# A change to a kernel

A Trainium2 kernel in raw Bass. Each change is traced through the code before it is run; then its result is given, and at the end why.

## The inputs

From the reference program:

~~~python
D_MODEL = 1024
BATCH = 1
SEQ = 256
DEPTH = 1
CTX_LEN = 256
GRID_W = 64
D_MIX = D_MODEL
HEAD_DIM = 64
D_POOL = D_MIX // 4
D_RWKV = (D_MIX - D_POOL) // 2
D_HGRN = D_MIX - D_POOL - D_RWKV
POOL_WINDOWS = (2, 4, 8, 16)
N_POOL_GROUPS = len(POOL_WINDOWS)
POOL_GROUP = D_POOL // N_POOL_GROUPS
H_RWKV = D_RWKV // HEAD_DIM
H_HGRN = D_HGRN // HEAD_DIM
LORA_W = 64
LORA_A = 64
N_DIR = 2
HGRN_CHUNK = 32
D_RWKV_IN = 3 * D_RWKV + N_DIR * (LORA_W + LORA_A)
D_IN = D_POOL + D_RWKV_IN + 2 * D_HGRN + N_DIR * D_HGRN + D_MIX
ALPHA = float((2 * DEPTH) ** 0.25)
BETA = float((8 * DEPTH) ** -0.25)
LN_EPS = 1e-5
GN_EPS = 64e-5
RMS_EPS = 1e-6
DEPTH_2 = 2
SB_HEADS = 8
FOX_HEADS = 8
DSA_HEADS = 8
DSA_KV_HEADS = 2
DSA_GROUP = DSA_HEADS // DSA_KV_HEADS
IDX_HEADS = 4
IDX_DIM = 64
BRANCH_WIDTH = SB_HEADS * HEAD_DIM
N_BRANCH = 3
D_FF = 4 * D_MODEL
ROPE_THETA = 500000.0
ROT_DIM = HEAD_DIM // 4
Q_BLOCK = 128
TOPK_MAX = 256
NORM_EPS = 1e-6
COL_TOTAL = sum(COL_SIZES)
def setup_inputs(seed=0):
    out = dict(first_inputs(seed))
    for name, value in second_inputs(seed + 1).items():
        if name != "x":
            out[name + "_2"] = value
    return out
def setup_inputs(seed=0):
    import zlib
    import numpy as np
    out = dict(_drawn_inputs(seed))
    spreads = {}
    factors = {'rwkv_a0': 4.52,
     'rwkv_gn_g': 3.821,
     'rwkv_gn_b': 5.895,
     'hgrn_norm_g': 3.7,
     'g_final_2': 7.443,
     'pool_scale': 3.165}
    for name, (base, spread) in spreads.items():
        noise = np.random.default_rng([zlib.crc32(name.encode()), seed]).standard_normal(out[name].shape)
        drawn = base * np.exp(spread * noise) if base else spread * noise
        out[name] = jnp.asarray(drawn.astype(out[name].dtype))
    for name, factor in factors.items():
        out[name] = (out[name] * factor).astype(out[name].dtype)
    return out
~~~

## The kernel

This version passes the check below. Parts that the changes do not touch are left out, as marked.

~~~python
from contextlib import ExitStack
import numpy as np
import concourse.bass as bass
from concourse import mybir
F32 = mybir.dt.float32
I32 = mybir.dt.int32
ALU = mybir.AluOpType
ACT = mybir.ActivationFunctionType
AX = mybir.AxisListType.X
P = 128
D = 1024
KT = D // P
T = 256
HALF = 64
MODC = 3 * D
N_RW = 384
JT = N_RW // P
D_IN = 4224
COLS2 = 7244
FF = 4 * D
LAYERS = 2
HEADS = 8
LN_EPS, GN_EPS, RMS_EPS, NORM_EPS = 1e-5, 64e-5, 1e-6, 1e-6
ALPHA = float(2 ** 0.25)
DECAY = float(np.exp(-0.5))
NEG = -1e38
TOPK = 64
TAKEN = -3e38
SLOTS = 3
NB = 8
CONST = {}
FIRST_CONST = 3 * P
def constants():
    parts, layer_parts = [], []
    def put(name, a, to=parts):
        CONST[name] = (sum(p.shape[1] for p in to), a.shape[1], to is layer_parts)
        to.append(np.asarray(a, np.float32))
# ... lines 38 to 43 left out
        up = (r // (2 * b) == c // (2 * b)) & (r // b % 2 == 0) & (c // b % 2 == 1)
# ... lines 45 to 49 left out
    for g, win in enumerate((2, 4, 8, 16)):
# ... lines 51 to 53 left out
        a = (row[:, None] == row[None, :]) & (x[:, None] >= lo[None, :]) & (x[:, None] <= hi[None, :])
        put(f"pool{g}", a / (hi - lo + 1)[None, :] - (r == c))
    s = np.concatenate([np.arange(P), np.arange(T)])[None, :]
    t = np.concatenate([np.arange(P)[:, None].repeat(P, 1), P + np.arange(P)[:, None].repeat(T, 1)], 1)
    put("strict", s < t, layer_parts)
    put("unstrict", s >= t, layer_parts)
    put("causal", np.where(s <= t, 0.0, NEG), layer_parts)
    put("keep", (np.arange(2 * T) % P != 0)[None, :].repeat(P, 0))
    k, m = r % HALF, c % HALF
    same = r // HALF == c // HALF
    put("rot", np.where(same & (m < 8) & (k == m + 8), -1.0, np.where(same & (m >= 8) & (m < 16) & (k == m - 8), 1.0, 0.0)),
        layer_parts)
    ch = np.arange(P) % HALF
    inv = np.float32(500000.0) ** (-(np.arange(0, 16, 2, dtype=np.float32)) / np.float32(16))
    put("freq", np.where(ch < 16, inv[ch % 8], 0.0)[:, None])
    return np.concatenate(parts, 1), np.concatenate(layer_parts, 1)
N_CONST, N_CONST2 = [x.shape[1] for x in constants()]
STACK_A = [("mod_b", 24), ("rwkv_w0", 6), ("rwkv_a0", 6), ("rwkv_k_k", 3), ("rwkv_k_a", 3), ("rwkv_r_k", 6),
           ("rwkv_gn_g", 3), ("rwkv_gn_b", 3), ("hgrn_lb_logits", 6), ("hgrn_norm_g", 3), ("pool_scale", 2),
           ("ln_g", 8), ("ln_b", 8), ("rwkv_shift", 33)]
STACK_B = [("g_mix_2", 16), ("g_mlp_2", 16), ("g_final_2", 8)]
ROWS_A = sum(n for _, n in STACK_A)
ROWS_B = sum(n for _, n in STACK_B)
COL = {}
for _n, (_name, _rows) in enumerate(STACK_A + STACK_B):
    COL[_name] = sum(n for _, n in (STACK_A + STACK_B)[:_n])
def rows_of(w, k0, k1, c0, c1):
    return w[k0 * P:k1 * P, c0:c1].rearrange("(k p) n -> p k n", p=P)
FIRST = ([("mod_w", 512 * n, 512 * n + 512) for n in range(6)]
# ... lines 83 to 85 left out
LAYER_IN = [[(0, 3080, 512)],
# ... lines 87 to 90 left out
N_IN = len(LAYER_IN)
LAYER_CHUNKS = N_IN + 3 + 2 + 8 + 8
assert LAYER_CHUNKS % SLOTS == 0
PIECES = [1] * len(FIRST) + [len(x) for x in LAYER_IN] + [1] * (LAYER_CHUNKS - N_IN)
def landed(n):
    return 16 * sum(PIECES[m] for m in range(n % SLOTS, n + 1, SLOTS))
SLOT_PER_LAYER = [16 * sum(PIECES[len(FIRST) + i] for i in range(LAYER_CHUNKS) if (len(FIRST) + i) % SLOTS == s)
                  for s in range(SLOTS)]
class Banks:
    def __init__(self, sem, name, plan, loops=0, first=0, banks=NB):
        self.plan, self.loops, self.first, self.banks = plan, loops, first, banks
        self.filled = sem(name + "_filled")
        self.emptied = {"A": sem(name + "_emptied_act"), "D": sem(name + "_emptied_dve")}
        self.at = {g: k for k, (g, _) in enumerate(plan) if g}
        self.n_filled = sum(1 for g, _ in plan if g)
        self.n_emptied = {e: sum(1 for g, x in plan if g and x == e) for e in "AD"}
        assert not loops or len(plan) % banks == 0
    def bank(self, g):
        return self.first + self.at[g] % self.banks
    def _full(self, g):
        return sum(1 for x, _ in self.plan[:self.at[g] + 1] if x)
    def _empty(self, g):
        e = self.plan[self.at[g]][1]
        return e, sum(1 for x, y in self.plan[:self.at[g] + 1] if x and y == e)
    def start(self, eng, which):
        if self.loops:
            sem, n = (self.filled, self.n_filled) if which == "P" else (self.emptied[which], self.n_emptied[which])
            eng.sem_inc(sem, n)
    def wait_filled(self, eng, g, it=0, before=0):
        n = self._full(g) + (0 if before or not self.loops else self.n_filled)
        eng.wait_ge(self.filled, it * self.n_filled + n)
    def wait_emptied(self, eng, g, it=0, before=0):
        e, n = self._empty(g)
        n += 0 if before or not self.loops else self.n_emptied[e]
        eng.wait_ge(self.emptied[e], it * self.n_emptied[e] + n)
    def wait_free(self, pe, g, it=0):
        k, before = self.at[g] - self.banks, 0
        while k < 0 or not self.plan[k][0]:
            if k < 0:
                if not self.loops or before:
                    return
                k, before = k + len(self.plan), 1
            else:
                k -= self.banks
        self.wait_emptied(pe, self.plan[k][0], it, before)
    def wait_all(self, eng):
        for e in "AD":
            if self.n_emptied[e]:
                eng.wait_ge(self.emptied[e], self.n_emptied[e] * (self.loops + 1 if self.loops else 1))
R_STEPS, H_STEPS = 13, 11
TURN = "RHHRHRHRHRHRHRHRHRHRHRRR"
def interleave(rwkv, hgrn):
    assert TURN.count("R") == R_STEPS and TURN.count("H") == H_STEPS
    for x in TURN:
        next(rwkv if x == "R" else hgrn)
    assert next(rwkv, None) is None and next(hgrn, None) is None
def padded(plan, banks=NB):
    return plan + [(None, None)] * (-len(plan) % banks)
PLAN_SETUP = ([("colsC", "D")] + [(f"mod{n}", "A") for n in range(4)] + [(f"xr{g}", "D") for g in range(4)]
              + [(f"mod{n}", "A") for n in range(4, 6)]
              + [("colsA", "D"), ("colsB", "D"), ("modT", "D")] + [(f"xt{k}", "A") for k in range(KT)]
              + [(f"fh{t}", "A") for t in range(12)] + [(f"u{t}", "D") for t in range(11)]
              + [("pv0", "D"), ("pv1", "D")] + [(f"g{n}", "A") for n in range(4)]
              + [(f"pool{n}", "A") for n in range(2)] + [(f"pmix{n}", "D") for n in range(2)])
H_BANKS, R_BANKS = 3, 5
PLAN_HGRN = padded([x for d in range(2) for x in
                    [(f"itok{d}", "A")] + [(f"diag{h}{d}", "D") for h in range(2)]
                    + [(f"lev{l}{h}{d}", "D") for l in range(7) for h in range(2)]
                    + [(f"cross{h}{d}", "A") for h in range(2)] + [ (f"ktok{d}", "A"), (f"state{d}", "D"), (f"o{d}", "D")]], H_BANKS)
PLAN_LORA = [(f"{x}{d}{j}", "A") for d in range(2) for j in range(JT) for x in ("w", "a")]
def plan_rwkv(d):
    p = [(f"kk{d}", "A"), (f"bonus{d}", "D"), (f"ktok{d}", "A"), (f"btok{d}", "A"), (f"vtok{d}", "A")]
    p += [(f"{x}{g}{d}", "D") for x in ("lbT", "lb", "lk", "ak", "ab") for g in range(2)]
    for l in range(1, 7):
        p += [(f"w{l}{g}{d}", "A") for g in range(2)]
        for g in range(2):
            p += [(f"x{l}{g}{d}", "D")] + ([(f"xt{l}{g}{d}", "D")] if l < 6 else [])
    for c in range(4):
        p += [(f"rhs{c}{d}", "A"), (f"u{c}{d}", "A")] + ([(f"y{c}{d}", "D")] if c >= 2 else [])
        p += [(f"s{c}{d}", "D")] if c < 3 else []
    return p
PLAN_RWKV = padded(plan_rwkv(0) + plan_rwkv(1), R_BANKS)
PLAN_READ = ([(f"ysum{n}", "D") for n in range(2)] + [(f"osq{n}", "A") for n in range(2)]
             + [(f"yvar{n}", "A") for n in range(2)] + [(f"wo{k}", "D") for k in range(KT)] + [("lnsum", "D"), ("lnvar", "A")])
DOTS = ((0, (0, 1, 2, 3)), (1, (0, 1)), (1, (2, 3)))
STEPS = [("B", h) for h in range(HEADS)] + [("A", h) for h in range(HEADS)] + [("C", h) for h in range(HEADS)]
def plan_layer():
# ... lines 178 to 191 left out
    p += [(f"br{b}{n}", "D") for b in range(3) for n in range(4)] + [(f"out{n}", "D") for n in range(4)] + [("ss2", "A")]
    p += [(f"up{n}", "A") for n in range(16)] + [(f"dn{n}", "D") for n in range(8)]
    return padded(p)
PLAN_LAYER = plan_layer()
PLAN_END = [("ssf", "A")] + [(f"fin{m}{n}", "A") for m in range(2) for n in range(2)]
def build(nc, a, out, first=True, second=True, dump=None):
    ctx = ExitStack()
    with ctx:
        sems = {}
        def sem(name):
            if name not in sems:
                sems[name] = ctx.enter_context(nc.semaphore(name))
            return sems[name]
        arena = ctx.enter_context(nc.sbuf_tensor("arena", [P, 207 * 256], F32))
        top = [0]
        def take(n, shape=None):
            v = arena[:, top[0]:top[0] + n]
            top[0] += n
            assert top[0] <= 207 * 256, top[0]
            if shape:
                names = "abcd"[:len(shape)]
                v = v.rearrange("p (" + " ".join(names) + ") -> p " + " ".join(names),
                                **{x: s for x, s in zip(names, shape)})
            return v
        psum = ctx.enter_context(nc.psum_tensor("psum", [P, NB, 512], F32))
# ... lines 217 to 224 left out
        EPS = [LN_EPS, GN_EPS, RMS_EPS, 1e-12]
        base = top[0]
        def eps(x):
            return epsc[:, EPS.index(x):EPS.index(x) + 1]
        def cst(name):
            o, n, of_layers = CONST[name]
            return (const2 if of_layers else const)[:, o:o + n]
        def cst_int(name):
            return cst(name).bitcast(I32)
        def col(name, n=0):
            return cols[:, COL[name] + n:COL[name] + n + 1]
# ... lines 236 to 258 left out
        sa = take(12 * 512, (2, 6, 512))
        lq, lk, li, pi, se = take(T), take(512), take(512), take(512), take(512)
        ql, kl = take(2 * T, (2, T)), take(2 * T, (2, T))
        acc = take(512, (4, P))
        cross = take(2 * P, (2, P))
        itok, ktok = take(512, (4, P)), take(2 * P, (2, P))
# ... lines 265 to 270 left out
        slot1 = ring[:, 1].rearrange("p k n -> p (k n)").rearrange("p (u t) -> p u t", t=P)
        nlb, akm, abm, rkt, rbt, rvt = [slot1[:, n:n + k] for n, k in ((0, 8), (8, 4), (12, 4), (16, 4), (20, 4), (24, 4))]
        rrhs, ru, rs, stmp = [slot1[:, n] for n in range(28, 32)]
        xi, xti, ww, lkm = [ring[:, 2, 2 * n:2 * n + 2, :].rearrange("p a b -> p (a b)").rearrange("p (u t) -> p u t", t=P)
                            for n in range(4)]
        e1, e2, mid = take(4), take(4), take(4)
        end_first = top[0]
        txw = rl
        sqr = rlkv[:, 0:JT * T]
        sqo, yc, rsd, rso = [v.rearrange("p a b -> p (a b)")[:, 0:JT * T] for v in (xi, xti, ww, lkm)]
        top[0] = share
        x4 = take(4 * D, (4, D))
# ... lines 283 to 286 left out
        assert top[0] > share + (JT * T + 9 * 512)
        xt = take(KT * 512, (KT, 512))
        pv = take(2 * T, (2, T))
        pooled = take(2 * T, (2, T))
# ... lines 291 to 319 left out
        fc, fe, fs, fn = [take(T) for _ in range(4)]
        fct = take(16, (2, 8))
        qcr, qir = yy[:, 0:4], yy[:, 4:6]
        top_attn = top[0]
        top[0] = work0
        sq = take(KT * T, (KT, T))
        assert top[0] <= top_attn
        hff = arena[:, base + KT * T:base + KT * T + 32 * T].rearrange("p (k t) -> p k t", t=T)
        assert KT * T + 32 * T <= (2 * KT + 36) * T
        fin = arena[:, base + KT * T:base + KT * T + 2 * D].rearrange("p (m n) -> p m n", m=2)
        setup = Banks(sem, "setup", PLAN_SETUP)
        hg = Banks(sem, "hgrn", PLAN_HGRN, JT, R_BANKS, H_BANKS)
        lora = Banks(sem, "lora", PLAN_LORA)
        rw = Banks(sem, "rwkv", PLAN_RWKV, JT, 0, R_BANKS)
        rd = Banks(sem, "read", PLAN_READ)
        ly = Banks(sem, "layer", PLAN_LAYER, LAYERS)
        en = Banks(sem, "end", PLAN_END)
        s_slot = [sem(f"slot{s}_landed") for s in range(SLOTS)]
        s_used = sem("chunks_used")
        s_const = sem("constants_landed")
        s_tables = sem("tables_landed")
        s_in = sem("inputs_landed")
        s_out = sem("out_landed")
        def bank(b, g):
            return psum[:, b.bank(g), :]
        def flip(ap, d):
            v = ap.rearrange("p (s t) -> p s t", t=T)
            return v[:, :, ::-1] if d else v
        def pair(ap, n):
            return seqs(ap[:, bass.ds(n, 1), :].rearrange("p a t -> p (a t)"))
        def flat2_(ap):
            return ap.rearrange("p (u t) -> p u t", t=P)
        def ht_flat(k):
            return ht[:, k, :]
        def seqs(ap):
            return ap.rearrange("p (s t) -> p s t", t=T)
        def use_chunk(pe, n, l=0):
            s = n % SLOTS
            pe.wait_ge(s_slot[s], l * SLOT_PER_LAYER[s] + landed(n))
            return ring[:, s]
        def vars_of():
            return dict(xr=xr, ht=ht)
        N_SMALL = len(STACK_A) + len(STACK_B) + 5
        block = ctx.enter_context(nc.Block())
        @block.sync
        def _(sp):
            sp.dma_start(const[:, 0:FIRST_CONST], a["const"][:, 0:FIRST_CONST]).then_inc(s_const, 16)
            for n, (w, c0, c1) in enumerate(FIRST):
                if not first:
                    sp.sem_inc(s_slot[n % SLOTS], 16)
                    if n == 1:
                        sp.dma_start(const[:, FIRST_CONST:], a["const"][:, FIRST_CONST:]).then_inc(s_tables, 16)
                    continue
                if n >= SLOTS:
                    sp.wait_ge(s_used, n - SLOTS + 1)
                if n == 16:
                    sp.wait_ge(sem("heads_done"), 1)
                sp.dma_start(ring[:, n % SLOTS, :, 0:c1 - c0], rows_of(a[w][0], 0, KT, c0, c1)).then_inc(
                    s_slot[n % SLOTS], 16)
                if n == 1:
                    sp.dma_start(const[:, FIRST_CONST:], a["const"][:, FIRST_CONST:]).then_inc(s_tables, 16)
            def chunk(l, i, pieces):
                n = len(FIRST) + i
                sp.wait_ge(s_used, l * LAYER_CHUNKS + n - SLOTS + 1)
                sp.sem_inc(sem("loads_begun"), 1)
                for dst, src in pieces:
                    sp.dma_start(dst, src).then_inc(s_slot[n % SLOTS], 16)
            def slot(i):
                return ring[:, (len(FIRST) + i) % SLOTS]
            def layer_row(w, l, rows, c0, c1, k0=0, k=KT):
                v = w.rearrange("l k n -> (l k) n")
                return v[bass.ds(l * rows + k0 * P, k * P), c0:c1].rearrange("(k p) n -> p k n", p=P)
# ... lines 392 to 447 left out
        def norm_sum(pe, take_bank, b, g, ready, l):
            v = take_bank(b, g, l)
            for k in range(KT):
                pe.wait_ge(sem(ready), l * KT + k + 1)
                mm = pe.matmul(v[:, 0:T], cst("ones"), sq[:, k, :], start=k == 0, stop=k == KT - 1)
            mm.then_inc(b.filled, 1)
        def rwkv_tensor(pe, j, d, take_bank, turn):
# ... lines 455 to 468 left out
            def scores(name, left, right, chunks=range(4)):
                for h in range(2):
                    b = take_bank(rw, f"{name}{h}{d}", j)
                    r = slice(h * HALF, (h + 1) * HALF)
                    for i, c in enumerate(chunks):
                        q = (i if right is rlr else c) * P
                        mm = pe.matmul(b[:, i * P:(i + 1) * P], left[r, c * P:(c + 1) * P], right[r, q:q + P], start=True, stop=True)
                    mm.then_inc(rw.filled, 1)
            scores("lbT", rla, pexc)
            scores("lb", pexc, rla)
            scores("lk", km, pexc)
            scores("ak", km, rlr, (2, 3))
            scores("ab", rla, rlr, (2, 3))
            yield
            def units(name, left, right, g):
                b = take_bank(rw, name, j)
                for u in range(4):
                    mm = pe.matmul(b[:, u * P:(u + 1) * P], left[:, 4 * g + u, :], right[:, 4 * g + u, :], start=True, stop=True)
                mm.then_inc(rw.filled, 1)
            for l in range(1, 7):
                for g in range(2):
                    rw.wait_emptied(pe, f"x{l - 1}{g}{d}" if l > 1 else f"lbT{g}{d}", j)
                    rw.wait_emptied(pe, f"xt{l - 1}{g}{d}" if l > 1 else f"lb{g}{d}", j)
                    units(f"w{l}{g}{d}", nlb, xi, g)
                for g in range(2):
                    rw.wait_emptied(pe, f"w{l}{g}{d}", j)
                    units(f"x{l}{g}{d}", xti, ww, g)
                    if l < 6:
                        units(f"xt{l}{g}{d}", ww, xti, g)
                yield
            rw.wait_emptied(pe, f"vtok{d}", j)
            rw.wait_emptied(pe, f"x61{d}", j)
            halves = [slice(h * HALF, (h + 1) * HALF) for h in range(2)]
            for c in range(4):
                b = take_bank(rw, f"rhs{c}{d}", j)
                for h, r in enumerate(halves):
                    pe.matmul(b[:, r], lkm[:, 4 * h + c, :], rvt[:, c, r], start=h == 0, stop=False, skip_group_check=True)
                if c:
                    rw.wait_emptied(pe, f"s{c - 1}{d}", j)
# ... lines 508 to 511 left out
                if c >= 2:
# ... lines 513 to 515 left out
                    for h, r in enumerate(halves):
                        pe.matmul(y[r, 0:P], rvt[:, c, r], akm[:, 2 * h + q, :], start=False, stop=False, skip_group_check=True)
                rw.wait_emptied(pe, f"rhs{c}{d}", j)
                for h, r in enumerate(halves):
                    mm = pe.matmul(u[:, r], xi[:, 4 * h + c, :], rrhs[:, r], start=True, stop=True)
                mm.then_inc(rw.filled, 1)
                if c < 3:
# ... lines 523 to 525 left out
                if c >= 2:
                    for h, r in enumerate(halves):
                        mm = pe.matmul(y[r, 0:P], ru[:, r], abm[:, 2 * h + q, :], start=False, stop=h == 1, skip_group_check=True)
                    mm.then_inc(rw.filled, 1)
                if c < 3:
                    pe.matmul(b[:, 0:P], rbt[:, c, :], ru, start=False, stop=True).then_inc(rw.filled, 1)
                yield
        def hgrn_tensor(pe, j, d, take_bank, turn):
# ... lines 534 to 538 left out
            def pair_scores(g, keys, queries):
                for h in range(2):
                    b = take_bank(hg, f"{g}{h}{d}", j)
                    r = slice(h * HALF, (h + 1) * HALF)
                    for m in range(2):
                        mm = pe.matmul(b[:, m * P:(m + 1) * P], keys[r, m * P:(m + 1) * P],
                                       queries[r, m * P:(m + 1) * P], start=True, stop=True)
                    mm.then_inc(hg.filled, 1)
            pe.wait_ge(sem("h_level_ready"), j * 18 + d * 9 + 1)
            pair_scores("diag", lk[:, T:2 * T], lq)
            yield
            for l in range(7):
                pe.wait_ge(sem("h_level_ready"), j * 18 + d * 9 + l + 1)
                pair_scores(f"lev{l}", kl[:, l % 2], ql[:, l % 2])
                yield
            pe.wait_ge(sem("h_level_ready"), j * 18 + d * 9 + 8)
            for h in range(2):
                b = take_bank(hg, f"cross{h}{d}", j)
                r = slice(h * HALF, (h + 1) * HALF)
                pe.matmul(b[:, 0:P], kl[r, 1, 0:P], ql[r, 1, P:2 * P], start=True, stop=True).then_inc(hg.filled, 1)
            yield
            pe.wait_ge(sem("h_level_ready"), j * 18 + d * 9 + 9)
            b = take_bank(hg, f"ktok{d}", j)
            for c in range(2):
                mm = turn(b[:, c * P:(c + 1) * P], kl[:, 0, c * P:(c + 1) * P])
            mm.then_inc(hg.filled, 1)
            hg.wait_emptied(pe, f"ktok{d}", j)
# ... lines 566 to 572 left out
            b = take_bank(hg, f"o{d}", j)
            pe.matmul(b[:, 0:T], hstate, ql[:, 0], start=True, stop=False, skip_group_check=True)
            for h in range(2):
                r = slice(h * HALF, (h + 1) * HALF)
                pe.matmul(b[r, 0:P], itok[:, 2, r], acc[:, 2 * h, :], start=False, stop=False, skip_group_check=True)
                pe.matmul(b[r, P:2 * P], itok[:, 2, r], cross[:, h, :], start=False, stop=False, skip_group_check=True)
                mm = pe.matmul(b[r, P:2 * P], itok[:, 3, r], acc[:, 2 * h + 1, :], start=False, stop=h == 1,
                               skip_group_check=True)
            mm.then_inc(hg.filled, 1)
# ... lines 582 to 586 left out
            def tiles(g, w, cs, src=ht, ks=KT, ready=None):
                b = take_bank(ly, g, l)
                for i, c in enumerate(cs):
                    for k in range(ks):
                        if ready and i == 0:
                            pe.wait_ge(sem(ready), l * KT + k + 1)
                        mm = pe.matmul(b[:, i * T:(i + 1) * T], w[:, k, c:c + P], src[:, k, :], start=k == 0, stop=k == ks - 1)
                mm.then_inc(ly.filled, 1)
            def tokens(g, w, c, n, m=None):
                b = take_bank(ly, g, l)
                for i, mm_ in enumerate((0, 1) if m is None else (m,)):
                    for k in range(KT):
                        mm = pe.matmul(b[:, i * n:(i + 1) * n], ht[:, k, mm_ * P:(mm_ + 1) * P], w[:, k, c:c + n],
                                       start=k == 0, stop=k == KT - 1)
                mm.then_inc(ly.filled, 1)
# ... lines 602 to 666 left out
                def gate_tile(k0, k1):
                    for k in range(k0, k1):
                        mm = pe.matmul(gate[:, 0:T], w[:, k, i % 4 * P:(i % 4 + 1) * P], ht[:, k, :], start=k == 0, stop=k == KT - 1)
                    return mm
# ... lines 671 to 725 left out
        def _(pe):
            ident, ones, blocks = cst("ident"), cst("ones"), cst("blocks")
            def used():
                pe.drain().then_inc(s_used, 1)
            def take_bank(b, g, it=0):
                b.wait_free(pe, g, it)
                return bank(b, g)
            def turn(dst, src):
                n = src.shape[0]
                return pe.transpose(dst, src, ident[0:n, 0:n])
            def parameter_columns():
                pe.wait_ge(s_in, 16 * N_SMALL)
                for g, st, n in (("colsA", stackA, ROWS_A), ("colsB", stackB, ROWS_B)):
                    turn(take_bank(setup, g)[:, 0:n], st[0:n, :]).then_inc(setup.filled, 1)
            def raw_latent():
                pe.wait_ge(sem("x_landed"), 32)
                for g in range(4):
                    b = take_bank(setup, f"xr{g}")
                    for k in range(2):
                        for m in range(2):
                            o = k * T + m * P
                            mm = turn(b[:, o:o + P], x4[:, 2 + m, (2 * g + k) * P:(2 * g + k + 1) * P])
                    mm.then_inc(setup.filled, 1)
# ... lines 749 to 751 left out
            if first:
# ... lines 753 to 775 left out
                def project(g, w, c0, n0=0, n1=512):
                    b = take_bank(setup, g)
                    for k in range(KT):
                        if g == "fh0":
                            setup.wait_emptied(pe, f"xt{k}")
                        mm = pe.matmul(b[:, n0:n1], w[:, k, c0:c0 + P], xt[:, k, n0:n1], start=k == 0, stop=k == KT - 1)
                    return mm
# ... lines 783 to 899 left out
        def norm_scalar(act, b, g, squares, l, done, emptied, wait):
            act.activation(rsq[:, 0:1], one_, ACT.Sqrt)
            for k in range(KT):
                wait(k)
                act.activation(sq[:, k, :], xr[:, k, :], ACT.Square)
                done(squares)
            b.wait_filled(act, g, l)
            emptied(b, act.activation(rsq, bank(b, g)[:, 0:T], ACT.Sqrt, bias=eps(NORM_EPS), scale=1.0 / D))
        def layer_scalar(act, l, copy, done, emptied):
            def out_of(g, dst, scale=1.0, n=2):
                ly.wait_filled(act, g, l)
                b = bank(ly, g)
                src = b[:, 0:n * T]
                emptied(ly, copy(dst, src.rearrange("p (a t) -> p a t", a=n) if n == 2 else src, scale))
            norm_scalar(act, ly, "ss1", "squares1", l, done, emptied, lambda k: ly.wait_emptied(act, f"dn{k}", l, before=1))
            out_of("qc0", qcr[:, 0:2])
            out_of("qc1", qcr[:, 2:4])
# ... lines 917 to 932 left out
            act.wait_ge(sem("queries_cleared"), 1)
            for x, dst, scale in (("qa", qa, 1.0), ("ka", ka, 1.0), ("va", va, 1.0), ("qb", qb, 0.125), ("kb", kb, 1.0), ("vb", vb, 1.0)):
                if x == "va":
                    for n, (m, hs) in enumerate(DOTS):
# ... lines 937 to 941 left out
                for n in range(2):
                    if x[0] == "v":
                        ly.wait_filled(act, f"{x}{n}", l)
                        emptied(ly, copy(dst[:, n, :], bank(ly, f"{x}{n}")))
                    elif x[0] == "q":
                        ly.wait_filled(act, f"{x}{n}", l)
                        for par in range(2):
                            r = slice(par * HALF, (par + 1) * HALF)
                            ins = copy(dst[r, 4 * n + par:4 * n + 4:2], bank(ly, f"{x}{n}")[r].rearrange("p (a t) -> p a t", a=2), scale)
                        emptied(ly, ins)
                    else:
                        out_of(f"{x}{n}", dst[:, 2 * n:2 * n + 2], scale)
            def weights_out(i):
                ly.wait_filled(act, f"wT{i}", l)
                emptied(ly, copy(wt[:, i % 2, :], bank(ly, f"wT{i}")[:, 0:384]))
            def values_out(i):
                kind, h = STEPS[i]
                ly.wait_filled(act, f"o{i}", l)
                r = slice(h % 2 * HALF, h % 2 * HALF + HALF)
                emptied(ly, copy(br[r, "ABC".index(kind), h // 2, :], bank(ly, f"o{i}")[r, 0:T]))
            for i in range(len(STEPS) + 1):
# ... lines 963 to 984 left out
                if i:
                    values_out(i - 1)
            norm_scalar(act, ly, "ss2", "squares2", l, done, emptied, lambda k: ly.wait_emptied(act, f"out{k // 2}", l))
            for n in range(16):
                ly.wait_filled(act, f"up{n}", l)
                emptied(ly, act.activation(hff[:, 2 * n:2 * n + 2, :], bank(ly, f"up{n}").rearrange("p (a t) -> p a t", a=2), ACT.Relu))
        def rwkv_scalar(act, j, d, copy, done, emptied):
            if d:
# ... lines 993 to 1016 left out
            done(f"r_decays{d}")
            for g, dst in (("ktok", rkt), ("btok", rbt), ("vtok", rvt)):
                rw.wait_filled(act, f"{g}{d}", j)
                emptied(rw, copy(dst.rearrange("p c t -> p (c t)"), bank(rw, f"{g}{d}")))
            yield
            yield
# ... lines 1023 to 1033 left out
        def hgrn_scalar(act, j, d, copy, done, emptied):
# ... lines 1035 to 1038 left out
            act.sem_inc(sem("turns_begun"), 1)
            act.activation(flip(lk, d), pair(hz, 3 * d + j), ACT.Sigmoid, scale=-1.0)
            act.activation(flip(pi, d), pair(hz, 3 * d + j), ACT.Sigmoid)
            copy(flip(li, d), pair(hi, j))
            copy(flip(lq, d), pair(hq, j))
            done(f"h_loaded{d}")
            hg.wait_filled(act, f"itok{d}", j)
# ... lines 1046 to 1058 left out
        def _(act):
            def copy(dst, src, scale=1.0):
                return act.activation(dst, src, ACT.Copy, scale=scale)
            def done(name):
                act.drain().then_inc(sem(name), 1)
            def emptied(b, ins):
                ins.then_inc(b.emptied["A"], 1)
            def angles():
                act.wait_ge(sem("angles_ready"), 1)
                act.activation(sin, ht_flat(0), ACT.Sin)
                act.activation(cos, ht_flat(1), ACT.Sin)
                done("rotary_ready")
# ... lines 1071 to 1075 left out
            if first:
# ... lines 1077 to 1087 left out
                for k in range(KT):
                    setup.wait_filled(act, f"xt{k}")
                    b = bank(setup, f"xt{k}")
                    for s in range(2):
                        ins = act.activation(xt[:, k, s * T:(s + 1) * T], b[:, s * T:(s + 1) * T], ACT.Identity,
                                             bias=modc[:, k, 1 - s:2 - s], scale=modc[:, KT + k, 1 - s:2 - s])
                    emptied(setup, ins)
# ... lines 1095 to 1135 left out
                done("y_squared")
                for x, dst, e, ready in (("osq", rso, RMS_EPS, "o_scales"), ("yvar", rsd, GN_EPS, "y_scales")):
                    for n, k in ((0, 2), (1, 1)):
                        rd.wait_filled(act, f"{x}{n}")
                        emptied(rd, act.activation(dst[:, 2 * n * T:(2 * n + k) * T], bank(rd, f"{x}{n}")[:, 0:k * T], ACT.Ln,
                                                   bias=eps(e), scale=1.0 / HALF))
                    act.drain()
                    act.activation(dst, dst, ACT.Exp, scale=-0.5)
                    done(ready)
                act.wait_ge(sem("ln_centred"), 1)
# ... lines 1146 to 1151 left out
            if second:
# ... lines 1153 to 1156 left out
                norm_scalar(act, en, "ssf", "squares_f", 0, done, emptied,
                            lambda k: ly.wait_emptied(act, f"dn{k}", LAYERS, before=1))
                for m in range(2):
                    for n in range(2):
                        en.wait_filled(act, f"fin{m}{n}")
                        emptied(en, copy(fin[:, m, n * 512:(n + 1) * 512], bank(en, f"fin{m}{n}")))
        def normed(dve, gain, fence, done, ready):
            dve.reciprocal(rsq, rsq)
            fence()
            for k in range(KT):
                dve.scalar_tensor_tensor(ht[:, k, :], xr[:, k, :], gain[:, k:k + 1], rsq, ALU.mult, ALU.mult)
                done(ready)
        def first_vector(dve, done, emptied, bc, fence, held):
# ... lines 1170 to 1186 left out
            dve.tensor_scalar(lbc[:, :, 0:1], lbw.unsqueeze(2), 0.0, None, ALU.max)
            fence()
            dve.tensor_scalar(lbc[:, :, 1:2], lbc[:, :, 0:1], -1.0, 1.0, ALU.mult, ALU.add)
            dve.wait_ge(sem("rotary_ready"), 1)
            for t in range(11):
                setup.wait_filled(dve, f"u{t}")
                b, u = seqs(bank(setup, f"u{t}")), seqs(us[:, t, :])
                if t < JT:
                    b, u = b[:, 1:2], u[:, 1:2]
                dve.tensor_scalar(u, b, col("rwkv_shift", 11 + t), None, ALU.mult)
                fence()
                dve.scalar_tensor_tensor(u[:, :, 1:], b[:, :, :T - 1], col("rwkv_shift", t), u[:, :, 1:], ALU.mult, ALU.add)
                fence()
                emptied(setup, dve.scalar_tensor_tensor(u[:, :, :T - 1], b[:, :, 1:], col("rwkv_shift", 22 + t), u[:, :, :T - 1],
                                                        ALU.mult, ALU.add))
            done("shifted")
            for m in range(2):
                setup.wait_filled(dve, f"pv{m}")
                emptied(setup, dve.tensor_copy(pv[:, m, :], bank(setup, f"pv{m}")[:, 0:T]))
            for n in range(2):
                setup.wait_filled(dve, f"pmix{n}")
                emptied(setup, dve.scalar_tensor_tensor(mix[:, n, :], bank(setup, f"pmix{n}")[:, 0:T], col("pool_scale", n),
                                                        mix[:, n, :], ALU.mult, ALU.mult))
            for n, name in enumerate(("rwkv_k_k", "rwkv_k_a", "rwkv_k_a")):
                dve.tensor_copy(rc[:, :, n:n + 1], cols[:, COL[name]:COL[name] + JT].unsqueeze(2))
            for d in range(2):
                o = COL["rwkv_r_k"] + JT * d
                dve.tensor_copy(rc[:, :, 3 + d:4 + d], cols[:, o:o + JT].unsqueeze(2))
            fence()
            dve.tensor_scalar(rc[:, :, 2:3], rc[:, :, 2:3], -1.0, 1.0, ALU.mult, ALU.add)
            for v in (nlb, lkm, akm, abm):
                dve.memset(v, 0.0)
            fence()
            rw.start(dve, "D")
            hg.start(dve, "D")
            with dve.Fori(0, JT) as j:
                for d in range(2):
                    interleave(rwkv_vector(dve, j, d, done, emptied, bc, fence, held),
                               hgrn_vector(dve, j, d, done, emptied, bc, fence, held))
            rw.wait_all(dve)
            done("heads_done")
            yflat, bflat = yacc.rearrange("p j t -> p (j t)"), bon.rearrange("p j t -> p (j t)")
            for n, k in ((0, 2), (1, 1)):
                rd.wait_filled(dve, f"ysum{n}")
                r = slice(2 * n * T, (2 * n + k) * T)
                emptied(rd, dve.scalar_tensor_tensor(yc[:, r], bank(rd, f"ysum{n}")[:, 0:k * T], -1.0 / HALF, yflat[:, r], ALU.mult, ALU.add))
            done("y_centred")
            dve.tensor_scalar(xr, xr, ALPHA, None, ALU.mult)
            dve.wait_ge(sem("o_scales"), 1)
            dve.tensor_tensor(rso, rso, oacc.rearrange("p j t -> p (j t)"), ALU.mult)
            fence()
            for jj in range(JT):
                dve.scalar_tensor_tensor(mix[:, 5 + jj, :], rso[:, jj * T:(jj + 1) * T], col("hgrn_norm_g", jj), mix[:, 5 + jj, :],
                                         ALU.mult, ALU.mult)
            done("o_mixed")
            dve.wait_ge(sem("y_scales"), 1)
            dve.tensor_tensor(yc, yc, rsd, ALU.mult)
            fence()
            for jj in range(JT):
                r = slice(jj * T, (jj + 1) * T)
                dve.tensor_scalar(yc[:, r], yc[:, r], col("rwkv_gn_g", jj), col("rwkv_gn_b", jj), ALU.mult, ALU.add)
            fence()
            dve.tensor_tensor(yc, yc, bflat, ALU.add)
            fence()
            dve.tensor_tensor(mix[:, 2:5, :], mix[:, 2:5, :], yc.rearrange("p (j t) -> p j t", t=T), ALU.mult)
            done("y_mixed")
            for k in range(KT):
                rd.wait_filled(dve, f"wo{k}")
                emptied(rd, dve.scalar_tensor_tensor(xr[:, k, :], bank(rd, f"wo{k}")[:, 0:T], modc[:, 2 * KT + k, 0:1], xr[:, k, :],
                                                     ALU.mult, ALU.add))
            rd.wait_filled(dve, "lnsum")
            fence()
            emptied(rd, dve.scalar_tensor_tensor(xr, bc(bank(rd, "lnsum")[:, 0:T], KT), -1.0 / D, xr, ALU.mult, ALU.add))
            done("ln_centred")
            rd.wait_emptied(dve, "lnvar")
            dve.reciprocal(rl[:, 0:T], rl[:, 0:T])
            fence()
            dve.tensor_tensor(xr, xr, bc(rl[:, 0:T], KT), ALU.mult)
            fence()
            for k in range(KT):
                dve.tensor_scalar(xr[:, k, :], xr[:, k, :], col("ln_g", k), col("ln_b", k), ALU.mult, ALU.add)
            done("residual_ready")
        def hgrn_vector(dve, j, d, done, emptied, bc, fence, held):
            dve.tensor_copy(lbp, lbc[:, bass.ds(3 * d + j, 1), :].rearrange("p a b -> p (a b)"))
            dve.wait_ge(sem(f"h_loaded{d}"), j + 1)
            dve.memset(se, 1.0)
            fence()
            dve.tensor_scalar(pi, pi, lbp[:, 1:2], lbp[:, 0:1], ALU.mult, ALU.add)
            dve.tensor_scalar(lk, lk, lbp[:, 1:2], None, ALU.mult)
            fence()
            def operands(l):
                s = l % 2
                tok = slice(T, 2 * T) if l < 8 else slice(0, T)
                dve.tensor_tensor(ql[:, s], lq, pi[:, T:2 * T], ALU.mult)
                dve.tensor_tensor(kl[:, s], lk[:, tok], se[:, tok], ALU.mult)
                done("h_level_ready")
            operands(0)
            for h in range(2):
                hg.wait_filled(dve, f"diag{h}{d}", j)
                emptied(hg, dve.tensor_tensor(acc[:, 2 * h:2 * h + 2], flat2_(bank(hg, f"diag{h}{d}")[:, 0:T]),
                                              bc(cst("ident"), 2), ALU.mult))
            yield
            for l in range(8):
                n = 1 << l
                pv_ = pi.rearrange("p (n h b) -> p n h b", h=2, b=n)
                sv_ = se.rearrange("p (n h b) -> p n h b", h=2, b=n)
                blocks = T // n
                end = pv_[:, :, 1, n - 1:n].to_broadcast([P, blocks, n])
                dve.tensor_tensor(sv_[:, :, 0, :], sv_[:, :, 0, :], end, ALU.mult)
                fence()
                end = pv_[:, :, 0, n - 1:n].to_broadcast([P, blocks, n])
                dve.tensor_tensor(pv_[:, :, 1, :], pv_[:, :, 1, :], end, ALU.mult)
                fence()
                operands(l + 1)
                if l < 7:
                    for h in range(2):
                        held(hg, f"lev{l}{h}{d}", j)
                        emptied(hg, dve.copy_predicated(acc[:, 2 * h:2 * h + 2], bc(cst_int(f"up{l}"), 2),
                                                        flat2_(bank(hg, f"lev{l}{h}{d}")[:, 0:T])))
                yield
            hg.wait_filled(dve, f"state{d}", j)
            emptied(hg, dve.tensor_tensor(hstate, bank(hg, f"state{d}")[:, 0:P], cst("blocks"), ALU.mult))
            yield
            hg.wait_filled(dve, f"o{d}", j)
            o = oacc[:, bass.ds(j, 1), :].rearrange("p a t -> p (a t)")
            b = bank(hg, f"o{d}")[:, 0:T]
            if d == 0:
                emptied(hg, dve.tensor_copy(o, b))
            else:
                emptied(hg, dve.tensor_tensor(o, b[:, ::-1], o, ALU.add))
            fence()
            yield
        def rwkv_vector(dve, j, d, done, emptied, bc, fence, held):
            dve.tensor_copy(pc, rc[:, bass.ds(j, 1), :].rearrange("p a b -> p (a b)"))
            done(f"r_columns{d}")
            dve.wait_ge(sem(f"r_loaded{d}"), j + 1)
            dve.memset(rs, 0.0)
            done(f"r_state_zero{d}")
            dve.tensor_copy(xi, bc(cst("ident"), 8))
            dve.tensor_copy(xti, bc(cst("ident"), 8))
            dve.tensor_scalar(kkr, rlk, pc[:, 0:1], None, ALU.mult)
            dve.tensor_scalar(km, rla, pc[:, 1:2], pc[:, 2:3], ALU.mult, ALU.add)
            dve.tensor_tensor_scan(rl, cst("keep"), rsw, 0.0, ALU.mult, ALU.add)
            fence()
            dve.tensor_tensor(km, km, rlk, ALU.mult)
            dve.tensor_copy(mid, rl[:, HALF - 1::P])
            fence()
            rlv_ = rl.rearrange("p (c t) -> p c t", t=P)
            dve.tensor_tensor(rlv_, rlv_, mid.unsqueeze(2).to_broadcast([P, 4, P]), ALU.subtract)
            fence()
            dve.tensor_tensor(rsw, rl, rsw, ALU.subtract)
            done(f"r_cumulated{d}")
            yield
            dve.wait_ge(sem(f"r_norm{d}"), j + 1)
            dve.tensor_tensor(kkr, kkr, rn, ALU.mult)
            fence()
            dve.tensor_tensor(rla, kkr, rla, ALU.mult)
            dve.scalar_tensor_tensor(rn[:, 0:T], rlr, pc[:, 3 + d:4 + d], km[:, T:2 * T], ALU.mult, ALU.mult)
            fence()
            dve.wait_ge(sem(f"r_decays{d}"), j + 1)
            dve.tensor_tensor(pexc, kkr, pexc, ALU.mult)
            dve.tensor_tensor(km, km, pinv, ALU.mult)
            dve.scalar_tensor_tensor(rla, rla, -1.0, pinv, ALU.mult, ALU.mult)
            dve.tensor_tensor(rlr, rlr, pinc[:, T:2 * T], ALU.mult)
            dve.tensor_tensor(e1[:, 0:3], pinc[:, P - 1:3 * P:P], e2[:, 1:4], ALU.mult)
            done(f"r_operands{d}")
            rw.wait_filled(dve, f"bonus{d}", j)
            b = bank(rw, f"bonus{d}")[:, 0:T]
            o = bon[:, bass.ds(j, 1), :].rearrange("p a t -> p (a t)")
            if d == 0:
                emptied(rw, dve.tensor_tensor(o, b, rlv[:, T:2 * T], ALU.mult))
            else:
                emptied(rw, dve.tensor_tensor(kkr[:, 0:T], b, rlv[:, T:2 * T], ALU.mult))
                fence()
                dve.tensor_tensor(o, kkr[:, 0:T][:, ::-1], o, ALU.add)
            yield
            def put(dst, mask, g):
                n = dst.shape[1]
                return dve.copy_predicated(dst, bc(cst_int(mask), n), flat2_(bank(rw, g)[:, 0:n * P]))
            for g in range(2):
                held(rw, f"lbT{g}{d}", j)
                emptied(rw, put(xi[:, 4 * g:4 * g + 4], "up0", f"lbT{g}{d}"))
            for g in range(2):
                held(rw, f"lb{g}{d}", j)
                put(nlb[:, 4 * g:4 * g + 4], "after", f"lb{g}{d}")
                emptied(rw, put(xti[:, 4 * g:4 * g + 4], "down0", f"lb{g}{d}"))
            for g in range(2):
                held(rw, f"lk{g}{d}", j)
                emptied(rw, put(lkm[:, 4 * g:4 * g + 4], "before", f"lk{g}{d}"))
            for name, dst in (("ak", akm), ("ab", abm)):
                for g in range(2):
                    held(rw, f"{name}{g}{d}", j)
                    emptied(rw, put(dst[:, 2 * g:2 * g + 2], "upto", f"{name}{g}{d}"))
            yield
            for l in range(1, 7):
                for g in range(2):
                    fence()
                    held(rw, f"x{l}{g}{d}", j)
                    emptied(rw, put(xi[:, 4 * g:4 * g + 4], f"up{l}", f"x{l}{g}{d}"))
                    if l < 6:
                        held(rw, f"xt{l}{g}{d}", j)
                        emptied(rw, put(xti[:, 4 * g:4 * g + 4], f"down{l}", f"xt{l}{g}{d}"))
                yield
            for c in range(4):
                if c >= 2:
                    rw.wait_filled(dve, f"y{c}{d}", j)
                    b = bank(rw, f"y{c}{d}")[:, 0:P]
                    q = c - 2 if d == 0 else 3 - c
                    o = yacc[:, bass.ds(j, 1), q * P:(q + 1) * P].rearrange("p a t -> p (a t)")
                    if d == 0:
                        emptied(rw, dve.tensor_copy(o, b))
                    else:
                        emptied(rw, dve.tensor_tensor(o, b[:, ::-1], o, ALU.add))
                if c < 3:
                    fence()
                    rw.wait_filled(dve, f"s{c}{d}", j)
                    dve.tensor_tensor(stmp, bank(rw, f"s{c}{d}")[:, 0:P], rs, ALU.add)
                    fence()
                    emptied(rw, dve.scalar_tensor_tensor(rs, stmp, e1[:, c:c + 1], cst("blocks"), ALU.mult, ALU.mult))
                yield
        def layer_vector(dve, l, done, emptied, bc, fence):
            for n, name in enumerate(("g_mix_2", "g_mlp_2")):
                dve.tensor_copy(gcol[:, n, :], cols[:, bass.ds(l * KT + COL[name], KT)])
            dve.tensor_copy(bcol[0:8], bf[0:8, bass.ds(l, 1)])
            done("bias_column_ready")
            ly.wait_emptied(dve, "ss1", l)
            normed(dve, gcol[:, 0, :], fence, done, "h1_ready")
            ly.wait_filled(dve, "wi", l)
            emptied(ly, dve.tensor_scalar(wi, bank(ly, "wi")[:, 0:8].rearrange("p (m h) -> p m h", h=4), 0.5, None, ALU.mult))
            dve.wait_ge(sem("const2_landed"), 16)
            dve.wait_ge(sem("queries_cleared"), 1)
            for g, x, n, dst in (("rqc0", qcr[:, 0:2], 2, qc[:, 0:4]), ("rqc1", qcr[:, 2:4], 2, qc[:, 4:8]), ("rkc", kc, 2, None),
                                 ("rqi", qir, 2, qi), ("rki", ki.unsqueeze(1), 1, None)):
                ly.wait_filled(dve, g, l)
                rt = rot_t[:, 0:n * T].rearrange("p (a t) -> p a t", t=T)
                emptied(ly, dve.tensor_tensor(rt, bank(ly, g)[:, 0:n * T].rearrange("p (a t) -> p a t", t=T), bc(sin, n), ALU.mult))
                dve.tensor_tensor(x, x, bc(cos, n), ALU.mult)
                fence()
                if dst is None:
                    dve.tensor_tensor(x, x, rt, ALU.add)
                else:
                    for par in range(2):
                        r = slice(par * HALF, (par + 1) * HALF)
                        dve.tensor_tensor(dst[r, par::2], x[r], rt[r], ALU.add)
                fence()
            done("roped")
# ... lines 1433 to 1532 left out
            for n in range(16):
                ly.wait_emptied(dve, f"up{n}", l)
                v = hff[:, 2 * n:2 * n + 2, :]
                dve.tensor_tensor(v, v, v, ALU.mult)
# ... lines 1537 to 1542 left out
        def _(dve):
            def done(name):
                dve.drain().then_inc(sem(name), 1)
            def emptied(b, ins):
                ins.then_inc(b.emptied["D"], 1)
            def bc(ap, n, where=1):
                v = ap.unsqueeze(where)
                shape = list(v.shape)
                shape[where] = n
                return v.to_broadcast(shape)
            fence = dve.drain
            def held(b, g, it):
                b.wait_filled(dve, g, it)
                dve.sem_inc(sem("groups_met"), 1)
# ... lines 1557 to 1587 left out
            fence()
            dve.tensor_scalar(turns, ang, float(0.5 / np.pi), None, ALU.mult)
            big = float(3 << 22)
            for x in (big, -big):
                fence()
                dve.tensor_scalar(turns, turns, x, None, ALU.add)
            two_pi_hi = 6.28125
            for x in (two_pi_hi, float(2 * np.pi - two_pi_hi)):
                fence()
                dve.scalar_tensor_tensor(ang, turns, -x, ang, ALU.mult, ALU.add)
# ... lines 1598 to 1601 left out
            fence()
            dve.tensor_scalar(turns, turns, -1.0, float(np.pi / 2), ALU.mult, ALU.add)
            done("angles_ready")
            setup.wait_filled(dve, "colsA")
# ... lines 1606 to 1609 left out
            if first:
                first_vector(dve, done, emptied, bc, fence, held)
            else:
                done("residual_ready")
            if second:
# ... lines 1615 to 1617 left out
                with dve.Fori(0, LAYERS) as l:
                    layer_vector(dve, l, done, emptied, bc, fence)
                en.wait_emptied(dve, "ssf")
                normed(dve, cols[:, COL["g_final_2"]:COL["g_final_2"] + KT], fence, done, "final_ready")
            done("finished")
    return nc
_INS = ["x", "c", "ctx", "c_ctx", "mod_w", "mod_b", "w_in", "rwkv_shift", "pool_w", "pool_scale", "rwkv_w0", "rwkv_w_up",
# ... lines 1625 to 1627 left out
def kernel(**inputs):
# ... lines 1629 to 1633 left out
    for name in _INS + ["const", "const2"]:
        arr = tables[name] if name in tables else np.ascontiguousarray(inputs[name])
        arrays[f"in_{name}"] = arr
        args[name] = nc.dram_tensor(f"in_{name}", arr.shape, mybir.dt.from_np(arr.dtype), kind="ExternalInput").ap()
    out = nc.dram_tensor("out_0", (1, T, D), F32, kind="ExternalOutput").ap()
# ... lines 1639 to 1642 left out
~~~

## The check

Each version is built for the chip and then run in the instruction-level simulator with its race detector on. The run must end, and the outputs must be finite and agree with the reference within bounds. A version can fail by a data race, a semaphore race, a deadlock, NaN or inf, wrong values, a read of memory that it has not written, or a refusal by the build. The simulator fills memory that was never written with NaN and refuses most reads of bytes that still belong to an earlier tile. The race detector takes semaphore waits and drains, with what follows from them, as order. Queue order serves between TensorE's matmuls and transposes, except in the row-tile case below; on another engine it does not order a compute instruction's write after an earlier compute instruction's read, whatever the distance. It also counts as data races, when nothing orders them, two engines on one PSUM bank and 32-partition quadrant, reads included; two matmuls from different row tiles of one tiling mode into one bank and quadrant; and two Pool instructions in which different Q7 cores both read or both write the same 16 partitions, the cores being counted from each operand's start partition. A wait on an engine's compute instruction covers its earlier compute instructions. Most reads of SBUF or PSUM bytes last written under another tensor's name are refused, padding included.

## Change 1, to the kernel above

~~~diff
--- before.py
+++ after.py
@@ -347,6 +347,10 @@
             return v[:, :, ::-1] if d else v
         def pair(ap, n):
             return seqs(ap[:, bass.ds(n, 1), :].rearrange("p a t -> p (a t)"))
+        def blocks_of(ap, l):
+            return ap.rearrange("p (n h b) -> p n h b", h=2, b=1 << l)
+        def columns_of(ap, l, half):
+            return ap.rearrange("p u (n h b) -> p u n h b", h=2, b=1 << l)[:, :, :, half, :]
         def flat2_(ap):
             return ap.rearrange("p (u t) -> p u t", t=P)
         def ht_flat(k):
@@ -1277,8 +1281,13 @@
             def operands(l):
                 s = l % 2
                 tok = slice(T, 2 * T) if l < 8 else slice(0, T)
-                dve.tensor_tensor(ql[:, s], lq, pi[:, T:2 * T], ALU.mult)
-                dve.tensor_tensor(kl[:, s], lk[:, tok], se[:, tok], ALU.mult)
+                if l < 8:
+                    odd, even = (lambda v: blocks_of(v, l)[:, :, 1, :]), (lambda v: blocks_of(v, l)[:, :, 0, :])
+                    dve.tensor_tensor(odd(ql[:, s]), odd(lq), odd(pi[:, T:2 * T]), ALU.mult)
+                    dve.tensor_tensor(even(kl[:, s]), even(lk[:, tok]), even(se[:, tok]), ALU.mult)
+                else:
+                    dve.tensor_tensor(ql[:, s], lq, pi[:, T:2 * T], ALU.mult)
+                    dve.tensor_tensor(kl[:, s], lk[:, tok], se[:, tok], ALU.mult)
                 done("h_level_ready")
             operands(0)
             for h in range(2):
@@ -1301,8 +1310,9 @@
                 if l < 7:
                     for h in range(2):
                         held(hg, f"lev{l}{h}{d}", j)
-                        emptied(hg, dve.copy_predicated(acc[:, 2 * h:2 * h + 2], bc(cst_int(f"up{l}"), 2),
-                                                        flat2_(bank(hg, f"lev{l}{h}{d}")[:, 0:T])))
+                        emptied(hg, dve.copy_predicated(columns_of(acc[:, 2 * h:2 * h + 2], l, 1),
+                                                        bc(blocks_of(cst_int(f"up{l}"), l)[:, :, 1, :], 2),
+                                                        columns_of(flat2_(bank(hg, f"lev{l}{h}{d}")[:, 0:T]), l, 1)))
                 yield
             hg.wait_filled(dve, f"state{d}", j)
             emptied(hg, dve.tensor_tensor(hstate, bank(hg, f"state{d}")[:, 0:P], cst("blocks"), ALU.mult))
@@ -1360,6 +1370,9 @@
                 fence()
                 dve.tensor_tensor(o, kkr[:, 0:T][:, ::-1], o, ALU.add)
             yield
+            def put_columns(dst, mask, l, half, g):
+                return dve.copy_predicated(columns_of(dst, l, half), bc(blocks_of(cst_int(f"{mask}{l}"), l)[:, :, half, :], 4),
+                                           columns_of(flat2_(bank(rw, g)), l, half))
             def put(dst, mask, g):
                 n = dst.shape[1]
                 return dve.copy_predicated(dst, bc(cst_int(mask), n), flat2_(bank(rw, g)[:, 0:n * P]))
@@ -1382,10 +1395,10 @@
                 for g in range(2):
                     fence()
                     held(rw, f"x{l}{g}{d}", j)
-                    emptied(rw, put(xi[:, 4 * g:4 * g + 4], f"up{l}", f"x{l}{g}{d}"))
+                    emptied(rw, put_columns(xi[:, 4 * g:4 * g + 4], "up", l, 1, f"x{l}{g}{d}"))
                     if l < 6:
                         held(rw, f"xt{l}{g}{d}", j)
-                        emptied(rw, put(xti[:, 4 * g:4 * g + 4], f"down{l}", f"xt{l}{g}{d}"))
+                        emptied(rw, put_columns(xti[:, 4 * g:4 * g + 4], "down", l, 0, f"xt{l}{g}{d}"))
                 yield
             for c in range(4):
                 if c >= 2:
~~~

### Trace

1. The diff, hunk by hunk.
   - Helpers: `blocks_of(ap, l)` splits the free axis into (n, 2, 2^l). `columns_of(ap, l, half)` does so behind a unit axis `u` and keeps one half. No memory is touched.
   - `operands(l)`: for l < 8 only the odd half-blocks of `ql[:, s]` and the even half-blocks of `kl[:, s]` are written. For l = 8 the write stays full. `done("h_level_ready")` is kept.
   - HGRN level copy: `acc`, mask `up{l}` and bank `lev{l}{h}{d}` are restricted to odd half-blocks of columns.
   - `put_columns` is added in `rwkv_vector`.
   - RWKV levels 1 to 6: `xi` takes columns of half 1 with `up{l}`, and for l < 6 `xti` takes half 0 with `down{l}`.
   - Tensor-engine code, semaphores and the allocation are unchanged.

2. Shapes of the helpers. `lq` and each `ql[:, s]` are [P, 256]. At l = 0, b = 1 and n = 128, giving [P, 128, 1]. At l = 3, n = 16 and b = 8. At l = 7, b = 128 and n = 1, giving columns 128..255 for odd and 0..127 for even. For the 128-wide masks, l runs to 6: b = 64, n = 1. All splits divide evenly.

3. Are the level copies still legal operands? `columns_of(acc[:, 2h:2h+2], l, 1)` is [P, 2, n, b]; the mask is [P, 2 (step 0), n, b]; the PSUM bank is [P, 2, n, b]. Each has three free dims at most. The Trainium skill's page on vector scalar operands names a two-source layout of three 3-D patterns, and the SBUF page puts partitions in the start address and channel count, so three free dims fit. Only one tensor input (the bank) is in PSUM; the mask is in SBUF. The output is fp32 in SBUF. No refusal follows.

4. Does the narrower HGRN copy drop selected elements? The printed mask line is `up = ... & (r // b % 2 == 0) & (c // b % 2 == 1)`. Only odd column half-blocks can be true, and those are exactly half 1. Every true position is still copied.

5. The RWKV side. `put_columns` uses 4 units; `flat2_(bank(rw, g))` is [P, 4, 128] and `xi[:, 4g:4g+4]` is [P, 4, 128]. For `up{l}` the same argument as step 4 holds. The lines that make `down{l}` are left out, so its half is not asserted from print; a transpose of `up` would have c even and fit half 0. `xi` and `xti` are wholly written beforehand by `dve.tensor_copy(xi, bc(cst("ident"), 8))` and its twin, so the later full matmul reads of both find written data.

6. Order on the RWKV buffers. The fence at the head of each g and `held(...)` stand, and the increments are still on the copies. The tensor side still waits `x{l-1}` and `xt{l-1}` emptied. Nothing is lost there.

7. Now `operands`. Who reads `ql` and `kl`? `pair_scores(f"lev{l}", kl[:, l % 2], ql[:, l % 2])` reads `keys[r, m*P:(m+1)*P]` and `queries[r, m*P:(m+1)*P]` for m = 0, 1: all 256 columns of both. `diag` reads `lk[:, T:2*T]` and `lq`, which are loaded in full by ScalarE. `cross` reads `kl[r, 1, 0:P]` and `ql[r, 1, P:2*P]`. `ktok` and `o` read slot 0 in full after level 8.

8. Cross: level 7 has s = 1 and writes `kl[:, 1]` columns 0..127 and `ql[:, 1]` columns 128..255. These are exactly the columns read, under the wait for `h_level_ready` + 8. Level 8 writes slot 0 fully before `ktok`. Both are covered.

9. First trip, j = 0, d = 0, level 0, s = 0. DVE writes `ql[:, 0]` columns 1, 3, ..., 255 and `kl[:, 0]` columns 0, 2, ..., 254. Then `lev0` on TensorE reads columns 0..255 of both. So columns 0, 2, ... of `ql[:, 0]` and 1, 3, ... of `kl[:, 0]` are read without a write by this code. In the version before, the full `tensor_tensor` wrote them.

10. Level 1, s = 1: `ql[:, 1]` gets columns 2, 3, 6, 7, ...; `lev1` reads all of them. Columns 0, 1, 4, 5 of slot 1 are also unwritten. Level 2 writes columns 4..7 of each 8 in slot 0; column 0 of `ql[:, 0]` stays unwritten through levels 4 and 6 until level 8. From d = 1 on, slot 0 is full and holds old values, while slot 1 still lacks `ql` column 0, which no level 1, 3, 5 or 7 ever writes.

11. Could an earlier phase have written those bytes through the one `arena` tensor? `ql, kl` come from `take(2 * T, ...)` after `sa` (6144 words) and `lq, lk, li, pi, se` (2304 words). The overlay restarts at `share`: `x4` takes 4096, then some omitted takes, then `xt` 4096, `pv` 512 and `pooled` 512. The line defining `share` is left out.

12. The assert puts `xt` past `share + JT*T + 9*512` = share + 5376, a bound that suits buffers at the front of the share area being written while `xt` is live. If `sa` follows those, `ql` starts no earlier than share + 5376 + 6144 + 2304 = share + 13824. To reach that, `x4`, the omitted takes, `xt`, `pv` and `pooled` would have to total over 13824, meaning more than 4608 omitted words. Apart from the angles in `ht`, the second-layer overlays are written only after the heads. No printed line writes `ql` or `kl` except `operands`, and no printed memset covers them, whereas `nlb, lkm, akm, abm` are cleared for just such partial writes.

13. Does the stale half reach the result? In `lev`, a query column t affects only output column t, and a key column s only output row s. The mask takes even rows and odd columns, so selected entries depend on written columns only. The output values would therefore be right, and NaN would not enter `acc`. The fault is the matmul's read itself, which happens at j = 0, d = 0, `lev0`, on every schedule.

14. Is there also a race? The write of `operands(l + 2)` into slot s comes after `held(lev{l})` for both h, which waits for the matmul's completion. The first write is followed by the drain in `done`. Narrowing a write adds no new pair.

15. Forecast: the `lev0` matmul at the first trip reads half of `ql[:, 0]` and `kl[:, 0]`, which no printed line has written. The check counts such a read of unwritten memory as a failure, even though the mask would discard the results. It may show up as NaN in the PSUM bank, but the read comes first. The remaining doubt is the omitted layout, which might lay finite old data over these bytes.

Verdict before the run: it reads memory that it has not written, or goes out of bounds (chance of passing: 13 in 100).

### Result

The version read memory that it had not written, or went out of bounds.

~~~text
RuntimeError: Attempt to read data for sbuf tensor arena (id: 6) accessed memory that's partially uninitialized
~~~

## Trying a fix

Step 9 found it: the refused `arena` bytes are most likely the unwritten halves of `ql[:, 0]` and `kl[:, 0]` read by `lev0`; step 10 adds slot 1. Both slots need finite contents before `Fori`, and the clearing loop for `nlb, lkm, akm, abm` supplies them once.

~~~diff
--- before.py
+++ after.py
@@ -1219,5 +1219,5 @@
             fence()
             dve.tensor_scalar(rc[:, :, 2:3], rc[:, :, 2:3], -1.0, 1.0, ALU.mult, ALU.add)
-            for v in (nlb, lkm, akm, abm):
+            for v in (nlb, lkm, akm, abm, ql, kl):
                 dve.memset(v, 0.0)
             fence()
~~~

The memsets write every byte of both slots, and the fence orders them before `operands(0)`, so each level matmul reads written, finite data, and the masks discard the extra products. No semaphore count or space total changes. The risk is a setup buffer overlaid on these bytes and still in use; the wait for `pmix1` covers the earlier TensorE reads of `xt`, `pv` and `pooled`, and head buffers are separate takes. Only left-out users remain doubtful. Chance of passing: 89 in 100.

The patched version passed the check.

The run confirms that clearing `ql` and `kl` once before `Fori` is enough for the check; it was not run on a chip. The patch gives the holes defined contents, yet by the code the masks discard those products, so it mainly quiets the check while the outputs stay as they were. It costs two memsets before the loop and keeps every narrowed line.

## Why change 1 failed

The rule is the check's: no matmul may read memory never written, whether or not the result is used later. Before the change, the two full `tensor_tensor` products in `operands` wrote all 256 columns of each slot before every level matmul, which kept the whole-tile reads of `pair_scores` legal.

By the code the holes cannot reach an output, since the printed `up` mask takes only even row blocks and odd column blocks. On a chip the stale entries would be discarded, so only the checker objects (not run).

The trace in hindsight. The forecast was right. Step 9 decided it: 128 of 256 columns written per operand, 256 read by `lev0`. Step 10 holds too: column 0 of `ql[:, 1]` is in the even half at levels 1, 3, 5 and 7.

Steps 11 and 12 rested on the left-out definition of `share` and on an assumed order of buffers. The result settles that some bytes that were read had not been written, and the pass after clearing only `ql` and `kl` places them there. Step 5 left `down` open because its lines are not printed; the patched version keeps `put_columns`, and its pass bears that half out. Step 13's claim that the values stay right agrees with that pass.

To carry over. When a write is narrowed to the elements that a later mask selects, list every reader of that buffer: a matmul that still reads the whole tile needs the remaining bytes written earlier, even if its extra results are thrown away.
